# A change to a kernel

A Trainium2 kernel in raw Bass. Each change is traced through the code before it is run; then its result is given, and at the end why.

## The inputs

From the reference program:

~~~python
D_MODEL = 1024
BATCH = 1
SEQ = 512
DEPTH = 1
HEAD_DIM = 64
DIFF_HEADS = 4
DIFF_VDIM = 2 * HEAD_DIM
DIFF_WIDTH = DIFF_HEADS * DIFF_VDIM
DIL_HEADS = 4
DIL_WIDTH = DIL_HEADS * HEAD_DIM
DIL_WINDOWS = (128, 512, 2048)
DIL_DILATIONS = (1, 4, 16)
DIL_NKEYS = DIL_WINDOWS[0] // DIL_DILATIONS[0] + 1
MEM_HEADS = 4
MEM_WIDTH = MEM_HEADS * HEAD_DIM
N_MEM = 256
D_MIX = DIFF_WIDTH + DIL_WIDTH + MEM_WIDTH
C_DIFF_Q = 0
C_DIFF_K = C_DIFF_Q + DIFF_WIDTH
C_DIFF_V = C_DIFF_K + DIFF_WIDTH
C_DIL_Q = C_DIFF_V + DIFF_WIDTH
C_DIL_K = C_DIL_Q + DIL_WIDTH
C_DIL_V = C_DIL_K + DIL_WIDTH
C_MEM_Q = C_DIL_V + DIL_WIDTH
D_IN = C_MEM_Q + MEM_WIDTH
Q_BLOCK = 128
DIL_Q_BLOCK = 64
N_EXPERTS = 32
TOP_K = 4
D_FF = D_MODEL
SWIGLU_ALPHA = 1.702
SWIGLU_LIMIT = 7.0
MOE_BLOCK = 256
NORM_EPS = 1e-5
kernel_name = "hymba_diff_dilated_mem_moe_block"
_drawn_inputs = setup_inputs
def setup_inputs(seed: int = 0) -> dict:
    key = jax.random.key(seed)
    ks = jax.random.split(key, 18)
    f32 = jnp.float32
    def nrm(k, shape, scale):
        return jax.random.normal(k, shape, f32) * scale
    return {
        "x": nrm(ks[0], (BATCH, SEQ, D_MODEL), 1.0),
        "mem": nrm(ks[1], (BATCH, N_MEM, D_MODEL), 1.0),
        "attn_norm_g": 1.0 + nrm(ks[2], (DEPTH, D_MODEL), 0.02),
        "mem_norm_g": 1.0 + nrm(ks[3], (DEPTH, D_MODEL), 0.02),
        "w_in": nrm(ks[4], (DEPTH, D_MODEL, D_IN), D_MODEL ** -0.5),
        "diff_lambda_qk": nrm(ks[5], (DEPTH, 4, HEAD_DIM), 0.1),
        "diff_subln_g": 1.0 + nrm(ks[6], (DEPTH, DIFF_VDIM), 0.02),
        "w_mem_kv": nrm(ks[7], (DEPTH, D_MODEL, 2 * MEM_WIDTH), D_MODEL ** -0.5),
        "w_out": nrm(ks[8], (DEPTH, D_MIX, D_MODEL), D_MIX ** -0.5),
        "ffn_norm_g": 1.0 + nrm(ks[9], (DEPTH, D_MODEL), 0.02),
        "w_router": nrm(ks[10], (DEPTH, D_MODEL, N_EXPERTS), D_MODEL ** -0.5),
        "b_router": nrm(ks[11], (DEPTH, N_EXPERTS), 0.01),
        "w_gate_up": nrm(ks[12], (DEPTH, N_EXPERTS, D_MODEL, 2 * D_FF), D_MODEL ** -0.5),
        "b_gate_up": nrm(ks[13], (DEPTH, N_EXPERTS, 2 * D_FF), 0.01),
        "w_down": nrm(ks[14], (DEPTH, N_EXPERTS, D_FF, D_MODEL), D_FF ** -0.5),
        "b_down": nrm(ks[15], (DEPTH, N_EXPERTS, D_MODEL), 0.01),
        "final_norm_g": 1.0 + nrm(ks[16], (D_MODEL,), 0.02),
    }
def setup_inputs(seed=0):
    import zlib
    import numpy as np
    out = dict(_drawn_inputs(seed))
    spreads = {}
    factors = {'mem_norm_g': 6.366,
     'b_gate_up': 23.871,
     'b_down': 27.567,
     'final_norm_g': 8.171,
     'diff_lambda_qk': 3.029,
     'diff_subln_g': 6.07,
     'ffn_norm_g': 3.053,
     'b_router': 4.22}
    for name, (base, spread) in spreads.items():
        noise = np.random.default_rng([zlib.crc32(name.encode()), seed]).standard_normal(out[name].shape)
        drawn = base * np.exp(spread * noise) if base else spread * noise
        out[name] = __import__('jax').numpy.asarray(drawn.astype(out[name].dtype))
    for name, factor in factors.items():
        out[name] = (out[name] * factor).astype(out[name].dtype)
    return out
~~~

## The kernel

This version passes the check below. Parts that the changes do not touch are left out, as marked.

~~~python
import math
from contextlib import ExitStack
import numpy as np
import concourse.bass as bass
from concourse import mybir
F32 = mybir.dt.float32
F32R = mybir.dt.float32r
I32 = mybir.dt.int32
U32 = mybir.dt.uint32
ALU = mybir.AluOpType
ACT = mybir.ActivationFunctionType
AX_X = mybir.AxisListType.X
P = 128
D = 1024
KT = D // P
S = 512
NT = S // P
MEM = 256
DH = 64
HEADS = 4
DIL = ((128, 1), (512, 4), (2048, 16))
E = 32
TOPK = 4
FF = 1024
LIMIT = 7.0
ALPHA = 1.702
SIG_LIMIT = 1.0 / (1.0 + math.exp(-ALPHA * LIMIT))
EPS = 1e-5
LAM_INIT = 0.8 - 0.6 * math.exp(-0.3 * 0)
SCALE = DH ** -0.5
NEG = -1e30
UC = 512
HALF = KT // 2 * UC
PHASE_A_UNITS = 8
MAX_BLOCKS = 48
MAX_LOOPS = 46
# ... lines 37 to 43 stand in the diff
    slopes = [2.0 ** (-8.0 * (i + 1) / 8) for i in range(8)]
    out = np.full((8, P, S), NEG, np.float32)
    for h in range(HEADS):
        out[h] = np.where(dist >= 0, -slopes[2 * h] * dist / SCALE, NEG)
        count = sum(((dist % r == 0) & (dist <= w)).astype(int) for w, r in DIL) * (dist >= 0)
# ... lines 49 to 51 left out
def constants():
    c = np.zeros((P, N_CONST), np.float32)
    p = np.arange(P)
    c[:, C_IDENT:C_IDENT + P] = np.eye(P)
    c[:, C_TRI:C_TRI + P] = p[:, None] < p[None, :]
    c[:, C_ONES:C_ONES + P] = 1.0
# ... lines 58 to 63 stand in the diff
    short = [[(kind, p, qb) for kind in ("dil", "mem") for p in range(2)] for qb in range(NT)]
    tasks = diff[:14] + [("mix", 0, 0), ("mix", 0, 1)] + diff[14:] + [("mix", 0, 2)]
    tasks += short[0][:2] + [("mix", 0, 3)] + short[0][2:]
    for qb in range(1, NT):
        tasks += short[qb][:1] + [("mix", 1, qb - 1)] + short[qb][1:]
    return tasks + [None, ("mix", 1, NT - 1)]
def hymba_layer(nc, x, mem, attn_norm_g, mem_norm_g, w_in, diff_lambda_qk, diff_subln_g, w_mem_kv,
                w_out, ffn_norm_g, w_router, b_router, w_gate_up, b_gate_up, w_down, b_down,
                final_norm_g, const, postab, out):
# ... lines 73 to 75 left out
    h_dram = nc.dram_tensor("normed_rows", (S, D), F32).ap()
    y_dram = nc.dram_tensor("expert_rows", (TOPK * S, D), F32).ap()
    y_tiles = y_dram.rearrange("(t p r) d -> t p r d", p=P, r=TOPK)
# ... lines 79 to 85 left out
    with ExitStack() as ctx:
        def sb(name, shape, dt):
            return ctx.enter_context(nc.sbuf_tensor(name, shape, dt))
        def sem(name):
            return ctx.enter_context(nc.semaphore(name))
        raw = sb("raw", [P, 6, HALF], F32)
        w_hi = sb("w_hi", [P, 4, HALF], F32R)
        w_lo = sb("w_lo", [P, 4, HALF], F32R)
        R = sb("turned", [P, 2 * KT * S], F32R)
        F = sb("arena", [P, 15360], F32)
        cst = sb("cst", [P, N_CONST], F32)
        gains = sb("gains", [P, 3 * KT + 1], F32)
        stat = sb("stat", [P, 8, 8], F32)
        nrm = sb("nrm", [P, 4, 16], F32)
        lamw = sb("lamw", [P, 8], F32)
        gu_psum = ctx.enter_context(nc.psum_tensor("gu_bank", [P, 4 * 512], F32))
        psum = [gu_psum[:, i * 512:(i + 1) * 512] for i in range(4)]
        turn_psum = ctx.enter_context(nc.psum_tensor("turn_bank", [P, 2 * 512], F32))
# ... lines 104 to 109 stand in the diff
        ones = cst[:, C_ONES:C_ONES + P]
        iota = cst[:, C_IOTA:C_IOTA + P]
        g_attn, g_mem, g_ffn = (gains[:, i * KT:(i + 1) * KT] for i in range(3))
        g_mix = gains[:, 3 * KT:3 * KT + 1]
        act_hi = R[:, 0:KT * S].rearrange("p (k s) -> p k s", k=KT)
        act_lo = R[:, KT * S:].rearrange("p (k s) -> p k s", k=KT)
        xr = F[:, 0:4096].rearrange("p (t d) -> p t d", t=NT)
        x1 = [F[:, d0:d0 + D] for d0 in (2 * D, 3 * D, 0, D)]
        mr = F[:, 4096:6144].rearrange("p (t d) -> p t d", t=2)
        junk = F[:, 13312:14336]
        lam_in = F[:, 14336:14592].rearrange("p (a d) -> p a d", a=4)
        gain_rows = F[0:3 * KT + 1, 14592:14592 + P]
        qk = F[:, 0:7168].rearrange("p (i s) -> p i s", i=14)
        dil_v = F[:, 7168:8192].rearrange("p (t n) -> p t n", t=NT)
        mem_v = F[:, 8192:8704].rearrange("p (t n) -> p t n", t=2)
# ... lines 125 to 134 left out
        def small(n):
            at[0] += n
            assert at[0] <= 12288
            return F[:, at[0] - n:at[0]]
# ... lines 139 to 142 left out
        ntop = small(NT)
        gate_e = small(NT * TOPK).rearrange("p (t k) -> p t k", t=NT)
        gate_s = small(NT)
        picked = small(NT * TOPK * E).rearrange("p (t k e) -> p t k e", t=NT, k=TOPK)
        picked_slot = F[:, 9728:10240].rearrange("p (t k e) -> p t k e", t=NT, k=TOPK)
        chosen = small(NT * E).rearrange("p (t e) -> p t e", t=NT)
        n_blk = small(E)
        cum = small(4 * E).rearrange("p (i e) -> p i e", i=2)
        b_start = small(E)
        slots = small(NT * E).rearrange("p (t e) -> p t e", t=NT)
        slot_f = small(NT * TOPK)
        slot_i = small(NT * TOPK).bitcast(I32)
        loc_i = small(NT * TOPK).bitcast(I32)
        blk_i = small(NT * TOPK).bitcast(I32)
# ... lines 157 to 162 stand in the diff
        blk_hot = F[:, 8192:10496].rearrange("p (i j b) -> p i j b", i=NT * TOPK, j=3)
        e_cmp = F[:, 8192:9728].rearrange("p (b e) -> p b e", b=MAX_BLOCKS)
        tabs = F[:, 14336:14336 + 8 * MAX_BLOCKS].rearrange("p (i b) -> p i b", i=8)
        tok_f, gate_t, exp_f, idle_f = (tabs[:, i, :] for i in range(4))
        y_row_i = tabs[:, 4, :].bitcast(I32)
        tok_i = tabs[:, 5, :].bitcast(I32)
        exp_i = tabs[:, 6, :].bitcast(I32)
# ... lines 170 to 186 stand in the diff
        raw_in = [sem(f"raw_in{i}") for i in range(6)]
        hi_ready, lo_ready, half_used = sem("hi_ready"), sem("lo_ready"), sem("half_used")
        dve_seq = sem("dve_seq")
        squares = sem("squares")
        normed = sem("normed")
        turn_in, turn_hi, turn_lo = sem("turn_in"), sem("turn_hi"), sem("turn_lo")
        proj_in, proj_out = sem("proj_in"), sem("proj_out")
        lam_dots, lam_exp, lam_ready = sem("lam_dots"), sem("lam_exp"), sem("lam_ready")
        sc_ready, max_done, exp_done, prob_ready = (
            sem(n) for n in ("sc_ready", "max_done", "exp_done", "prob_ready"))
        pt_in, pt_out, mix_lo, pv_done, out_done, rows_normed = (
            sem(n) for n in ("pt_in", "pt_out", "mix_lo", "pv_done", "out_done", "rows_normed"))
        x_again, wo_in, wo_done = [sem(f"x_again{i}") for i in range(2)], sem("wo_in"), sem("wo_done")
        rows_out = sem("rows_out")
        router_in, g_row_in = sem("router_in"), sem("g_row_in")
        ht_in, ht_out, lg_in, lg_out = sem("ht_in"), sem("ht_out"), sem("lg_in"), sem("lg_out")
        top_ready, gates_e = sem("top_ready"), sem("gates_e")
# ... lines 204 to 216 stand in the diff
        third_back = [sem(f"third_back{t}") for t in range(NT)]
        last_back = [sem(f"last_back{t}") for t in range(NT)]
        out_sent = sem("out_sent")
        tasks = attention_tasks()
        real = {t: i for i, t in enumerate(t for t in tasks if t and t[0] != "mix")}
# ... lines 222 to 228 left out
        def is_real(t):
            return t is not None and t[0] != "mix"
# ... lines 231 to 256 left out
        BANK, BEFORE, last = {}, {}, {}
# ... lines 258 to 273 left out
        def wait_out(eng, j):
            t, k, c = OUTS[j]
            if t == NT - 1:
                eng.wait_ge(half_used, 12 + 2 * k + c + 1)
            else:
                eng.wait_ge(wo_in, sum(o[0] < NT - 1 for o in OUTS[:j + 1]))
        def wait_tile(eng, n):
            if TILES[n][5]:
                eng.wait_ge(half_used, 2 * TILES[n][0] + 2)
            else:
                eng.wait_ge(proj_in, sum(not t[5] for t in TILES[:n + 1]))
        GU, DN = KT, KT // 2
# ... lines 286 to 289 left out
        def _(sp):
            sp.dma_start(mr, mem_rows).then_inc(mem_in, 16)
            sp.dma_start(cst[:, :], const).then_inc(const_in, 16)
            for i, g in enumerate((attn_norm_g, mem_norm_g, ffn_norm_g)):
                sp.dma_start(gain_rows[i * KT:(i + 1) * KT, :], g.rearrange("o (k p) -> (o k) p", p=P)).then_inc(gains_in, 16)
            sp.dma_start(gain_rows[3 * KT:, :], diff_subln_g).then_inc(gains_in, 16)
            def first_phase(half):
                u, k0 = (half // 2, half % 2 * (KT // 2)) if half < 12 else out_halves[half - 12]
                sp.dma_start(raw[:, half % 4, :].rearrange("p (k n) -> p k n", k=KT // 2),
                             phase_a[u][:, k0:k0 + KT // 2, :]).then_inc(raw_in[half % 4], 16)
# ... lines 300 to 309 left out
            sp.dma_start(F[:, 2 * D:4 * D].rearrange("p (t d) -> p t d", t=2), x_rows[:, 0:2, :]).then_inc(x_again[0], 16)
            sp.wait_ge(pt_in, turned[("mix", 0, NT - 1)] + 1)
            sp.dma_start(F[:, 0:2 * D].rearrange("p (t d) -> p t d", t=2), x_rows[:, 2:4, :]).then_inc(x_again[1], 16)
# ... lines 313 to 318 left out
            def down(e, j, i, free):
                sp.wait_ge(lo_ready, free)
                sp.dma_start(raw[:, i % 6, :].rearrange("p (k n) -> p k n", k=2),
                             dn_dram[bass.ds(e, 1), :, 2 * j:2 * j + 2, :]
# ... lines 323 to 327 left out
            gate_up(0, 4, 4)
            gate_up(0, 5, 5)
            for t in (0, 2, 3):
                sp.wait_ge(normed, 6 + t + 1)
# ... lines 332 to 361 stand in the diff
                sp.wait_ge(lo_ready, split[t])
                sp.dma_start(back[:, t, :].rearrange("p (r d) -> p r d", r=2), y_tiles[t][:, 0:2, :]).then_inc(pair_back[t], 16)
            sp.wait_ge(lo_ready, split[5])
            sp.sem_inc(tail_go, 1)
            sp.wait_ge(y_sent, later)
            for t in range(NT):
                sp.dma_start(third[t], y_tiles[t][:, 2, :]).then_inc(third_back[t], 16)
            sp.wait_ge(y_sent, last)
            for t in range(NT):
                sp.dma_start(fourth[t], y_tiles[t][:, 3, :]).then_inc(last_back[t], 16)
            for t in range(NT):
                sp.wait_ge(fin_out, t + 1)
                sp.dma_start(out_rows[:, t, :], x1[t]).then_inc(out_sent, 16)
# ... lines 375 to 377 left out
        def _(pool):
            pool.dma_start(lam_in, diff_lambda_qk.to_broadcast([P, 4, DH])).then_inc(lam_in_s, 16)
            pool.wait_ge(exp_done, NR)
            pool.dma_start(w_rt, w_router[0].rearrange("(k p) e -> p k e", p=P)).then_inc(router_in, 16)
            pool.dma_start(br_row, b_router).then_inc(router_in, 16)
# ... lines 383 to 391 stand in the diff
                pool.tensor_copy(idx_gather, tok_i[:, column]).then_inc(idx_ready, 1)
                pool.wait_ge(idx_ready, n)
                pool.sem_inc(gather_go, 1)
# ... lines 395 to 410 stand in the diff
                pool.tensor_copy(idx_scatter, y_row_i[:, bass.ds(b, 1)]).then_inc(idx_ready, 1)
                pool.wait_ge(idx_ready, copied)
                pool.wait_ge(y_free, rows)
                pool.sem_inc(scatter_go, 1)
                pool.indirect_dma_start(y_dram, bass.IndirectOffsetOnAxis(idx_scatter, 0), y_row, None,
                                        bounds_check=TOPK * S - 1, oob_is_err=False).then_inc(y_sent, 16)
# ... lines 417 to 425 stand in the diff
            pool.wait_ge(h_in, loops * 16 + 32)
        @block.scalar
        def _(a):
            def hi(half, slot, raw_ap, raw_sem, value):
                a.wait_ge(raw_sem, value)
                if not isinstance(half, int) or half >= 4:
                    a.wait_ge(half_used, half - 3)
                a.activation(w_hi[:, slot, :], raw_ap, ACT.Copy).then_inc(hi_ready, 1)
            def hi_a(half):
                hi(half, half % 4, raw[:, half % 4, :], raw_in[half % 4], 16 * (half // 4 + 1))
            def hi_m(i, b=None):
                half, value = 16 + i, raw_value(i)
                hi(half if b is None else (b - 1) * 12 + half, half % 4, raw[:, i % 6, :],
                   raw_in[i % 6], value if b is None else (b - 1) * 32 + value)
# ... lines 440 to 463 left out
            def proj_evac(n, dst, width):
                wait_tile(a, n)
                a.activation(dst, psum[proj_bank(n)][:, 0:width], ACT.Copy).then_inc(proj_out, 1)
# ... lines 467 to 470 left out
            for k in range(KT):
                a.wait_ge(turn_in, KT + k + 1)
# ... lines 473 to 483 left out
            for i in range(STEPS):
# ... lines 485 to 489 left out
                if t is not None:
# ... lines 491 to 497 left out
                    else:
# ... lines 499 to 502 left out
                        a.activation(pt[:, r % 2, 0:heads, 0:n], pair_turn[:, 0:heads, 0:n], ACT.Copy).then_inc(pt_out, 1)
                t = task(i)
                if is_real(t):
# ... lines 506 to 509 left out
                    if t[0] == "mem":
                        if r >= 2:
                            a.wait_ge(pt_in, turned_index(r - 2) + 1)
                        for j in range(2):
                            ins = a.activation(probs[:, r % 2, j, 0:n], pair_sc[:, r % 2, j, 0:n], ACT.Exp,
                                               bias=st[:, 2 + j:3 + j], scale=SCALE, accum_out=st[:, 4 + j:5 + j])
                        ins.then_inc(exp_done, 1)
                    else:
                        for j in range(2):
                            ins = a.activation(probs[:, r % 2, j, 0:n], probs[:, r % 2, j, 0:n], ACT.Exp,
                                               bias=st[:, 2 + j:3 + j], accum_out=st[:, 4 + j:5 + j])
                        ins.then_inc(exp_done, 1)
            for t in range(NT):
                a.wait_ge(wo_done, X1_DONE[t])
                a.wait_ge(squares, 6 + t)
                mean_square(x1[t], t)
            for t in range(NT):
                for q in range(2):
                    i = 2 * t + q
                    a.wait_ge(ht_in, i + 1)
                    if t >= 2:
                        a.wait_ge(lg_in, t - 1)
                    a.activation(hT[:, t % 2, 4 * q:4 * q + 4, :],
                                 psum[i % 4][:, :].rearrange("p (k s) -> p k s", k=4), ACT.Copy).then_inc(ht_out, 1)
                hi_m(t)
            a.wait_ge(top_ready, 1)
# ... lines 536 to 541 stand in the diff
                             psum[6 + q][:, :].rearrange("p (k s) -> p k s", k=4), ACT.Copy).then_inc(xhi_ready, 1)
            def turn_act(q, n):
# ... lines 544 to 554 stand in the diff
                a.wait_ge(y_sent, sent)
                for c in range(2):
                    ins = a.activation(y_row[:, c * 512:(c + 1) * 512], psum[4 + c][:, :], ACT.Copy,
                                       scale=gate_t[:, column])
                ins.then_inc(y_free, 1)
# ... lines 560 to 579 stand in the diff
                hi_m(i)
            for i in range(GU, GU + 3):
                hi_m(i)
# ... lines 583 to 591 stand in the diff
                turn_act(0, b)
# ... lines 593 to 606 stand in the diff
            y_out(b * 12 + (16 + GU + DN), bass.ds(b, 1), b * 16 + 16)
            for t in range(NT):
                a.wait_ge(fin_sum, 3 * NT + t + 1)
                a.activation(back[:, t, 0:D], x1[t], ACT.Square, scale=1.0 / math.sqrt(D),
                             accum_out=nrm[:, 0, t:t + 1]).then_inc(squares, 1)
        @block.vector
        def _(v):
            seq = [0]
            def link(ins):
                seq[0] += 1
                ins.then_inc(dve_seq, 1)
                v.wait_ge(dve_seq, seq[0])
# ... lines 619 to 627 left out
            def lo(half, slot, raw_ap):
                v.wait_ge(hi_ready, half + 1)
                v.tensor_tensor(w_lo[:, slot, :], raw_ap, w_hi[:, slot, :].bitcast(F32),
                                ALU.subtract).then_inc(lo_ready, 1)
# ... lines 632 to 638 left out
            v.tensor_scalar(g_mix, g_mix, 1.0 - LAM_INIT, None, ALU.mult).then_inc(gains_ready, 1)
# ... lines 640 to 642 left out
            for t in range(2):
                v.tensor_scalar(mr[:, t, :], mr[:, t, :], nrm[:, 1, t:t + 1], None, ALU.mult).then_inc(normed, 1)
            lo_a(0)
            lo_a(1)
            for k in range(KT):
                v.wait_ge(turn_hi, k + 1)
                v.scalar_tensor_tensor(out=act_lo[:, k, 0:MEM], in0=psum[k][:, 0:MEM], scalar=g_mem[:, k:k + 1],
                                       in1=act_hi[:, k, 0:MEM].bitcast(F32), op0=ALU.mult,
                                       op1=ALU.subtract).then_inc(turn_lo, 1)
# ... lines 652 to 658 left out
            for t in range(NT):
                v.tensor_scalar(xr[:, t, :], xr[:, t, :], nrm[:, 1, t:t + 1], None, ALU.mult).then_inc(normed, 1)
# ... lines 661 to 665 left out
            for k in range(KT):
                v.wait_ge(turn_hi, KT + k + 1)
                v.scalar_tensor_tensor(out=act_lo[:, k, :], in0=psum[k][:, :], scalar=g_attn[:, k:k + 1],
                                       in1=act_hi[:, k, :].bitcast(F32), op0=ALU.mult,
                                       op1=ALU.subtract).then_inc(turn_lo, 1)
# ... lines 671 to 673 left out
            def soft(t):
# ... lines 675 to 678 left out
                if t[0] == "mem":
                    link(v.tensor_reduce(st[:, 0:2], pair_sc[:, r % 2, :, 0:n], AX_X, ALU.max))
                    v.tensor_scalar(st[:, 2:4], st[:, 0:2], -SCALE, None, ALU.mult).then_inc(max_done, 1)
# ... lines 682 to 689 left out
                v.tensor_scalar(st[:, 2:4], st[:, 0:2], -1.0, None, ALU.mult).then_inc(max_done, 1)
            def combine(t):
# ... lines 692 to 702 left out
                v.scalar_tensor_tensor(out=p1, in0=p2, scalar=st[:, 7:8], in1=p1, op0=ALU.mult,
                                       op1=ALU.add).then_inc(prob_ready, 1)
            mixes = [0]
            def finish(t):
                if t[0] == "mix":
# ... lines 708 to 712 left out
                    v.scalar_tensor_tensor(out=act_lo[part], in0=src, scalar=g_mix if t[1] == 0 else 1.0,
                                           in1=act_hi[part].bitcast(F32), op0=ALU.mult,
                                           op1=ALU.subtract).then_inc(mix_lo, 1)
# ... lines 716 to 720 left out
                if kind != "diff":
                    rows = qk[:, (8 if kind == "dil" else 12) + h, qb * P:(qb + 1) * P]
                    v.tensor_tensor(rows.rearrange("p (j d) -> p j d", j=2), o[:, 0:P].rearrange("p (j d) -> p j d", j=2),
                                    stat[:, r % 8, 6:8].unsqueeze(2).to_broadcast([P, 2, DH]),
                                    ALU.mult).then_inc(out_done, 1)
# ... lines 726 to 735 left out
                rows = qk[:, 0:HEADS, qb * P:(qb + 1) * P]
                v.tensor_tensor(rows, rows, nrm[:, 1, qb * HEADS:(qb + 1) * HEADS].unsqueeze(2)
                                .to_broadcast([P, HEADS, P]), ALU.mult).then_inc(rows_normed, 1)
            def add_residual(j):
# ... lines 740 to 744 left out
                v.tensor_tensor(half_row, psum[BANK["out", j]], half_row, ALU.add).then_inc(wo_done, 1)
# ... lines 746 to 762 left out
            for t in range(NT):
                v.scalar_tensor_tensor(out=xn[:, t, :], in0=x1[t], scalar=nrm[:, 1, t:t + 1], in1=g_row,
                                       op0=ALU.mult, op1=ALU.mult).then_inc(normed, 1)
# ... lines 766 to 772 left out
            v.tensor_scalar(ntop, top[:, :, 0], -1.0, None, ALU.mult).then_inc(top_ready, 1)
# ... lines 774 to 778 left out
            v.tensor_tensor(chosen, chosen, picked[:, :, 3, :], ALU.add).then_inc(chosen_ready, 1)
# ... lines 780 to 820 left out
            link(v.tensor_reduce(exp_f, e_cmp, AX_X, ALU.add))
            link(v.tensor_scalar(exp_f, exp_f, float(E - 1), None, ALU.min))
            link(v.tensor_copy(exp_i, exp_f))
            link(v.tensor_scalar(n_blk[:, 0:1], b_end[:, E - 1:E], 1.0, None, ALU.subtract))
            link(v.tensor_copy(loops_i, n_blk[:, 0:1]))
            pairs = NT * TOPK
            link(v.tensor_tensor(blk_hot[:, :, 2, :], blocks.unsqueeze(1).to_broadcast([P, pairs, MAX_BLOCKS]),
                                 blk_f.unsqueeze(2).to_broadcast([P, pairs, MAX_BLOCKS]), ALU.is_equal))
            v.tensor_tensor(blk_hot[:, :, 1, :], blk_hot[:, :, 2, :],
                            gate_e.rearrange("p t k -> p (t k)").unsqueeze(2).to_broadcast([P, pairs, MAX_BLOCKS]),
                            ALU.mult)
            v.tensor_tensor(blk_hot[:, :, 0, :], blk_hot[:, :, 2, :],
                            y_at.unsqueeze(2).to_broadcast([P, pairs, MAX_BLOCKS]), ALU.mult)
            for i in range(4):
# ... lines 835 to 840 stand in the diff
            link(v.tensor_scalar(idle_f, tok_f, 0.0, float(NO_ROW), ALU.is_equal, ALU.mult))
            link(v.scalar_tensor_tensor(out=tok_f, in0=tok_f, scalar=-1.0, in1=idle_f, op0=ALU.add, op1=ALU.add))
# ... lines 843 to 848 stand in the diff
                                hx[:, 4 * q:4 * q + 4, :].bitcast(F32), ALU.subtract).then_inc(xlo_ready, 1)
            def turn_act(q, n):
# ... lines 851 to 879 stand in the diff
                    lo_m(GU + i, b)
                turn_act(0, b * 2 - 1)
# ... lines 882 to 892 stand in the diff
            turn_act(0, b * 2 + 1)
            turn_act(1, b * 2 + 2)
            for r in range(TOPK):
                for t in range(NT):
# ... lines 897 to 904 left out
                    rows = third[t] if r == 2 else fourth[t] if r == 3 else back[:, t, r * D:(r + 1) * D]
                    v.tensor_tensor(x1[t], x1[t], rows, ALU.add).then_inc(fin_sum, 1)
            v.wait_ge(gf_in, 16)
            for pair in range(2):
                v.wait_ge(squares, 10 + 2 * pair + 2)
                rsqrt(2, 2 * pair)
                for t in (2 * pair, 2 * pair + 1):
                    v.scalar_tensor_tensor(out=x1[t], in0=x1[t], scalar=nrm[:, 1, t:t + 1], in1=g_final,
                                           op0=ALU.mult, op1=ALU.mult).then_inc(fin_out, 1)
        @block.tensor
        def _(pe):
            def three(bank, a, b, first=False, last=False):
# ... lines 917 to 926 stand in the diff
                u, width, turned_out, c0, s0, is_last = TILES[n]
                bank = psum[proj_bank(n)][:, 0:width]
                for k in range(KT) if part is None else range(part * (KT // 2), (part + 1) * (KT // 2)):
                    half = 2 * u + k // 4
                    at0 = k % 4 * UC + c0
                    if k % 4 == 0:
                        pe.wait_ge(lo_ready, half + 1)
                    if turned_out:
                        ins = three(bank, w_part(half % 4, at0, at0 + P),
                                    (act_hi[:, k, s0:s0 + width], act_lo[:, k, s0:s0 + width]), k == 0, k == KT - 1)
                    else:
                        ins = three(bank, (act_hi[:, k, s0:s0 + P], act_lo[:, k, s0:s0 + P]),
                                    w_part(half % 4, at0, at0 + width), k == 0, k == KT - 1)
                    if is_last and k == 3:
                        ins.then_inc(half_used, 1)
                if part != 0:
                    ins.then_inc(half_used if is_last else proj_in, 1)
            def project_out(j):
# ... lines 945 to 948 left out
                for kk in range(4):
                    rows = (slice(None), 4 * k + kk, slice(t * P, (t + 1) * P))
                    ins = three(psum[BANK["out", j]], (act_hi[rows], act_lo[rows]),
                                w_part(half % 4, kk * UC, (kk + 1) * UC), kk == 0, kk == 3)
                ins.then_inc(half_used if t == NT - 1 else wo_in, 1)
# ... lines 954 to 962 left out
            pe.transpose(psum[0][:, 0:3 * KT + 1], gain_rows, ident[0:3 * KT + 1, 0:3 * KT + 1]).then_inc(gains_turned, 1)
# ... lines 964 to 969 left out
            pe.wait_ge(turn_lo, KT)
# ... lines 971 to 978 left out
            pe.wait_ge(turn_lo, 2 * KT)
# ... lines 980 to 984 left out
            for i in range(ALL_STEPS):
                t = task(i)
                if is_real(t):
# ... lines 988 to 998 left out
                    for j in range(2):
                        rows = slice(j * DH, (j + 1) * DH)
# ... lines 1001 to 1004 left out
                if t is not None:
                    ti = turned[t]
                    if ti >= 1:
                        pe.wait_ge(pt_out, ti)
                        before = by_turn[ti - 1]
                        if before[0] == "mix":
                            pe.wait_ge(mix_lo, NT * before[1] + before[2] + 1)
# ... lines 1012 to 1048 left out
            for t in range(NT):
                pe.wait_ge(normed, 6 + t + 1)
                for q in range(2):
# ... lines 1052 to 1057 left out
                    ins.then_inc(ht_in, 1)
# ... lines 1059 to 1061 left out
                pe.matmul(psum[4 + t][:, 0:E], ones[0:1, :], br_row, start=False, stop=True).then_inc(lg_in, 1)
            pe.wait_ge(chosen_ready, 1)
            for t in range(NT):
                bank = psum[0][:, t * E:(t + 1) * E]
# ... lines 1066 to 1068 left out
            for t in range(NT):
                ins = pe.matmul(psum[0][:, NT * E:(NT + 1) * E], ones, chosen[:, t, :], start=t == 0, stop=t == NT - 1)
            ins.then_inc(rank_in, 1)
            for i in range(NT * TOPK):
                if i % 4 == 0:
                    pe.wait_ge(hot_ready, i // 4 + 1)
                ins = pe.matmul(psum[1][:, 0:2 * MAX_BLOCKS], lane_hot[:, i, :],
                                blk_hot[:, i, 0:2, :].rearrange("p j b -> p (j b)"),
                                start=i == 0, stop=i == NT * TOPK - 1)
            ins.then_inc(tab_in, 1)
            def half_in(i, b):
                half = 16 + i
                pe.wait_ge(lo_ready, half + 1 if b is None else (b - 1) * 12 + (half + 1))
                return half % 4
# ... lines 1083 to 1090 stand in the diff
                    ins = pe.transpose(psum[6 + k // 4][:, k % 4 * P:(k % 4 + 1) * P],
                                       h_row[:, k * P:(k + 1) * P], ident)
                ins.then_inc(xtp_done, 1)
            def turn_acts(n):
                pe.wait_ge(act_ready, n)
                for k in range(KT):
                    ins = pe.transpose(psum[6 + k // 4][:, k % 4 * P:(k % 4 + 1) * P],
                                       act[:, k * P:(k + 1) * P], ident)
                ins.then_inc(atp_done, 1)
            def down(j, i, b):
                slot = half_in(i, b)
                for kk in range(2):
# ... lines 1103 to 1140 stand in the diff
_INS = ["x", "mem", "attn_norm_g", "mem_norm_g", "w_in", "diff_lambda_qk", "diff_subln_g", "w_mem_kv", "w_out",
        "ffn_norm_g", "w_router", "b_router", "w_gate_up", "b_gate_up", "w_down", "b_down", "final_norm_g"]
def kernel(**inputs):
    import concourse.bacc as bacc
    from concourse.bass_utils import run_bass_kernel_spmd
# ... lines 1146 to 1153 left out
    args.append(nc.dram_tensor("out_0_dram", (1, S, D), F32, kind="ExternalOutput").ap())
# ... lines 1155 to 1157 left out
~~~

## The check

Each version is built for the chip and then run in the instruction-level simulator with its race detector on. The run must end, and the outputs must be finite and agree with the reference within bounds. A version can fail by a data race, a semaphore race, a deadlock, NaN or inf, wrong values, a read of memory that it has not written, or a refusal by the build. The simulator fills memory that was never written with NaN and refuses most reads of bytes that still belong to an earlier tile.

## Change 1, to the kernel above

~~~diff
--- before.py
+++ after.py
@@ -37,7 +37,8 @@
 NO_ROW = 2 * TOPK * S
 C_IDENT, C_TRI, C_ONES, C_IOTA = 0, P, 2 * P, 3 * P
 C_TOK = 4 * P
-N_CONST = C_TOK + NT
+C_ROWMOD = C_TOK + NT
+N_CONST = C_ROWMOD + 1
 def position_tables():
     p = np.arange(P)[:, None]
     dist = p - (np.arange(S)[None, :] - (S - P))
@@ -58,6 +59,7 @@
     c[:, C_IOTA:C_IOTA + P] = p[None, :]
     for t in range(NT):
         c[:, C_TOK + t] = TOPK * (t * P + p) + 1
+    c[:, C_ROWMOD] = p % E
     return c
 def attention_tasks():
     diff = [("diff", h, qb) for qb in range(NT) for h in range(HEADS)]
@@ -104,6 +106,7 @@
         psum += [turn_psum[:, i * 512:(i + 1) * 512] for i in range(2)]
         psum += [ctx.enter_context(nc.psum_tensor(f"bank{i}", [P, 512], F32))[:, :] for i in (6, 7)]
         pair_sc = gu_psum[:, :].rearrange("p (r j s) -> p r j s", r=2, j=2)
+        part_banks = [gu_psum[:, 2 * 512:], turn_psum[:, :], gu_psum[:, 0:2 * 512], gu_psum[:, 2 * 512:]]
         pair_turn = turn_psum[:, :].rearrange("p (j s) -> p j s", j=2)
         ident = cst[:, C_IDENT:C_IDENT + P]
         tri = cst[:, C_TRI:C_TRI + P]
@@ -157,6 +160,7 @@
         loc_f = small(NT * TOPK)
         blk_f = small(NT * TOPK)
         br_row = small(E)[0:1, :]
+        gate_map = small(NT * E).rearrange("p (t e) -> p t e", t=NT)
         lower = small(NT * TOPK * TOPK).rearrange("p (t k j) -> p t k j", t=NT, k=TOPK)
         y_at = small(NT * TOPK)
         lane_hot = F[:, 12288:14336].rearrange("p (i s) -> p i s", i=NT * TOPK)
@@ -170,17 +174,21 @@
         loops_i = tabs[:, 7, 0:1].bitcast(I32)
         idx_gather = F[:, 15000:15001].bitcast(I32)
         idx_scatter = F[:, 15001:15002].bitcast(I32)
-        bias_rows = F[:, 8192:8192 + 3 * FF]
-        bias_row = F[0:1, 11264:11264 + 3 * FF]
+        bias_in = F[:, 6144:6144 + FF]
+        b_dn = F[0:E, 7168:7168 + D]
+        gates_turned = F[0:E, 5120:5120 + S]
         h_row = F[:, 4096:5120]
-        y_row = F[:, 5120:6144]
-        up_t, act = F[:, 6144:7168], F[:, 7168:8192]
-        g_final = F[:, 8192:9216]
+        act = F[:, 5120:6144]
+        y_row = F[:, 6144:7168]
+        up_t, sig_t = F[:, 7168:8192], F[:, 8192:9216]
+        g_final = F[:, 9728:10752]
         back = raw[:, 0:NT, :]
         third = [raw[:, 4 + t // 2, t % 2 * D:(t % 2 + 1) * D] for t in range(NT)]
         fourth = [F[:, 4096 + t * D:4096 + (t + 1) * D] for t in range(NT)]
         hx, lx = (R[:, i * D:(i + 1) * D].rearrange("p (k s) -> p k s", k=KT) for i in (0, 1))
         ha, la = (R[:, i * D:(i + 1) * D].rearrange("p (k s) -> p k s", k=KT) for i in (2, 3))
+        bias = R[:, 4 * D:5 * D]
+        pick = R[:, 7 * D:7 * D + P]
         gains_turned, gains_ready = sem("gains_turned"), sem("gains_ready")
         const_in, gains_in, mem_in, x_in, pos_in, lam_in_s = (
             sem(n) for n in ("const_in", "gains_in", "mem_in", "x_in", "pos_in", "lam_in_s"))
@@ -204,13 +212,15 @@
         gather_go, scatter_go = sem("gather_go"), sem("scatter_go")
         chosen_ready, rank_in, hot_ready, tab_in, tab_ready = (
             sem(n) for n in ("chosen_ready", "rank_in", "hot_ready", "tab_in", "tab_ready"))
-        bias_in, spread_go, bias_ready, banks_open, gu_seeded, y_seeded = (
-            sem(n) for n in ("bias_in", "spread_go", "bias_ready", "banks_open", "gu_seeded", "y_seeded"))
+        bias_in_s, bias_ready = sem("bias_in_s"), sem("bias_ready")
         idx_ready, h_in, y_sent = (sem(n) for n in ("idx_ready", "h_in", "y_sent"))
         xtp_done, xhi_ready, xlo_ready = sem("xtp_done"), sem("xhi_ready"), sem("xlo_ready")
         atp_done, ahi_ready, alo_ready = sem("atp_done"), sem("ahi_ready"), sem("alo_ready")
-        up_ready, prod_ready, sig_ready, act_ready = (
-            sem(n) for n in ("up_ready", "prod_ready", "sig_ready", "act_ready"))
+        pick_ready = sem("pick_ready")
+        map_ready, map_in, map_out, part_in, part_added = (
+            sem(n) for n in ("map_ready", "map_in", "map_out", "part_in", "part_added"))
+        gu_done, up_ready, prod_ready, sig_ready, act_ready = (
+            sem(n) for n in ("gu_done", "up_ready", "prod_ready", "sig_ready", "act_ready"))
         y_free = sem("y_free")
         gf_in, fin_sum, fin_out, tail_go = sem("gf_in"), sem("fin_sum"), sem("fin_out"), sem("tail_go")
         pair_back = [sem(f"pair_back{t}") for t in range(NT)]
@@ -332,30 +342,20 @@
                 sp.dma_start(h_dram[t * P:(t + 1) * P, :], xn[:, t, :]).then_inc(rows_out, 16)
             gate_up(0, 6, 6, 17)
             gate_up(0, 7, 7, 18)
-            def biases(e_gu, e_y):
-                sp.dma_start(bias_row[:, 0:2 * FF], b_gate_up[0][e_gu, :]).then_inc(bias_in, 16)
-                sp.dma_start(bias_row[:, 2 * FF:3 * FF], b_down[0][e_y, :]).then_inc(bias_in, 16)
             sp.wait_ge(tab_ready, 1)
-            biases(slice(0, 1), slice(0, 1))
             loops = sp.value_load(loops_i[0:1, :], min_val=E - 1, max_val=MAX_LOOPS)
             with sp.Fori(1, loops + 1) as b:
                 before, e = (sp.value_load(exp_i[0:1, bass.ds(b + i, 1)], min_val=0, max_val=E - 1)
                              for i in (-1, 0))
-                sp.wait_ge(bias_ready, b)
-                biases(bass.ds(e, 1), bass.ds(before, 1))
                 for k in range(GU):
                     gate_up(e, k, GU + k, b * 12 + (7 + k))
                 for j in range(DN):
                     down(before, j, 2 * GU + j, b * 12 + (7 + GU + j))
             e = sp.value_load(exp_i[0:1, bass.ds(loops, 1)], min_val=0, max_val=E - 1)
-            sp.wait_ge(bias_ready, loops + 1)
-            biases(bass.ds(e, 1), bass.ds(e, 1))
             for j in range(DN):
                 down(e, j, GU + j, loops * 12 + (19 + j))
-            seeds, early, later = (sp.snap(n) for n in (loops + 2, loops * 16, loops * 16 + 16))
+            early, later = sp.snap(loops * 16), sp.snap(loops * 16 + 16)
             last, split = sp.snap(loops * 16 + 32), [sp.snap(loops * 12 + (23 + n)) for n in range(6)]
-            sp.wait_ge(gu_seeded, seeds)
-            sp.dma_start(g_final, final_norm_g.unsqueeze(0).to_broadcast([P, D])).then_inc(gf_in, 16)
             sp.wait_ge(y_sent, early)
             sp.sem_inc(tail_go, 1)
             for t in range(NT):
@@ -383,9 +383,17 @@
             pool.dma_start(g_row, ffn_norm_g.to_broadcast([P, D])).then_inc(g_row_in, 16)
             pool.wait_ge(normed, 6 + 2)
             pool.dma_start(h_dram[P:2 * P, :], xn[:, 1, :]).then_inc(y_sent, 16)
-            pool.wait_ge(tab_ready, 1)
             pool.wait_ge(rows_out, 16 * (NT - 1))
             pool.wait_ge(y_sent, 16)
+            pool.wait_ge(ht_in, 2 * NT)
+            for g in range(2):
+                for i in range(2):
+                    r0 = (2 * g + i) * E
+                    pool.dma_start(bias_in[r0:r0 + E, :].rearrange("e (c n) -> e c n", c=2),
+                                   b_gate_up[0].rearrange("e (c g n) -> g e c n", c=2, g=2)[g]).then_inc(bias_in_s, 16)
+            pool.dma_start(b_dn, b_down[0]).then_inc(bias_in_s, 16)
+            pool.wait_ge(tab_ready, 1)
+            pool.dma_start(g_final, final_norm_g.unsqueeze(0).to_broadcast([P, D])).then_inc(gf_in, 16)
             loops = pool.value_load(loops_i[0:1, :], min_val=E - 1, max_val=MAX_LOOPS)
             def gather(column, n):
                 n = n if isinstance(n, int) else pool.snap(n)
@@ -395,16 +403,9 @@
                 pool.indirect_dma_start(h_row, None, h_dram,
                                         bass.IndirectOffsetOnAxis(idx_gather, 0),
                                         bounds_check=S - 1, oob_is_err=False).then_inc(h_in, 16)
-            def spread(n_in):
-                pool.wait_ge(bias_in, n_in)
-                pool.sem_inc(spread_go, 1)
-                pool.partition_broadcast(bias_rows, bias_row).then_inc(bias_ready, 1)
             gather(slice(0, 1), 1)
-            spread(32)
             pool.wait_ge(xtp_done, 1)
             gather(slice(1, 2), 2)
-            pool.wait_ge(gu_seeded, 1)
-            spread(64)
             def scatter(b, n_idx):
                 copied, rows, sent = pool.snap(n_idx), pool.snap(b + 2), pool.snap(b * 16 + 16)
                 pool.wait_ge(y_sent, sent)
@@ -417,9 +418,6 @@
             with pool.Fori(1, loops + 1) as b:
                 pool.wait_ge(xtp_done, b + 1)
                 gather(bass.ds(b + 1, 1), b * 2 + 1)
-                pool.wait_ge(gu_seeded, b + 1)
-                pool.wait_ge(y_seeded, b)
-                spread(b * 32 + 64)
                 scatter(b - 1, b * 2 + 2)
             scatter(loops, loops * 2 + 3)
             pool.wait_ge(y_sent, loops * 16 + 32)
@@ -536,6 +534,8 @@
             for t in range(NT):
                 a.activation(gate_e[:, t, :], top[:, t, 0:TOPK], ACT.Exp, bias=ntop[:, t:t + 1],
                              accum_out=gate_s[:, t:t + 1]).then_inc(gates_e, 1)
+            a.wait_ge(map_in, 1)
+            a.activation(gates_turned, psum[7][0:E, :], ACT.Copy).then_inc(map_out, 1)
             def turn_x(q, n):
                 a.wait_ge(xtp_done, n)
                 a.activation(hx[:, 4 * q:4 * q + 4, :],
@@ -544,11 +544,9 @@
                 a.wait_ge(atp_done, n)
                 a.activation(ha[:, 4 * q:4 * q + 4, :],
                              psum[6 + q][:, :].rearrange("p (k s) -> p k s", k=4), ACT.Copy).then_inc(ahi_ready, 1)
-            def sigmoid(n, turns=None):
+            def sigmoid(n):
                 a.wait_ge(prod_ready, n)
-                if turns is not None:
-                    a.wait_ge(atp_done, turns)
-                a.activation(act, gu_psum[:, :].rearrange("p (i two) -> p two i", two=2)[:, 0, :], ACT.Sigmoid,
+                a.activation(sig_t, gu_psum[:, :].rearrange("p (i two) -> p two i", two=2)[:, 0, :], ACT.Sigmoid,
                              scale=ALPHA).then_inc(sig_ready, 1)
             def y_out(used, column, sent):
                 a.wait_ge(half_used, used)
@@ -560,20 +558,6 @@
             a.wait_ge(tab_ready, 1)
             a.sem_inc(y_free, 1)
             loops = a.value_load(loops_i[0:1, :], min_val=E - 1, max_val=MAX_LOOPS)
-            def seed_gu(n, read=None):
-                a.wait_ge(bias_ready, n)
-                if read is not None:
-                    a.wait_ge(sig_ready, read)
-                banks, rows = (z.rearrange("p (i two) -> p two i", two=2) for z in (gu_psum[:, :], bias_rows[:, 0:2 * FF]))
-                a.activation(banks[:, 0, :], rows[:, 0, :], ACT.Copy)
-                a.activation(banks[:, 1, :], rows[:, 1, :], ACT.Copy, bias=1.0).then_inc(gu_seeded, 1)
-            def seed_y(n, read=None):
-                a.wait_ge(bias_ready, n)
-                if read is not None:
-                    a.wait_ge(y_free, read)
-                a.activation(turn_psum[:, :], bias_rows[:, 2 * FF:3 * FF], ACT.Copy).then_inc(y_seeded, 1)
-            a.wait_ge(banks_open, 1)
-            seed_gu(1)
             turn_x(0, 1)
             turn_x(1, 1)
             for i in range(4, GU):
@@ -583,9 +567,7 @@
             sigmoid(1)
             turn_x(0, 2)
             turn_x(1, 2)
-            seed_gu(2, 1)
             hi_m(GU + 3)
-            seed_y(2)
             with a.Fori(1, loops + 1) as b:
                 for i in range(4, 7):
                     hi_m(GU + i, b)
@@ -593,14 +575,12 @@
                 turn_act(1, b)
                 for i in range(7, 12):
                     hi_m(GU + i, b)
-                sigmoid(b + 1, b)
+                sigmoid(b + 1)
                 turn_x(0, b + 2)
                 turn_x(1, b + 2)
-                seed_gu(b + 2, b + 1)
                 for i in range(12, 16):
                     hi_m(GU + i, b)
                 y_out(b * 12 + (16 + GU), bass.ds(b - 1, 1), b * 16)
-                seed_y(b + 2, b + 1)
             b = loops
             turn_act(0, b + 1)
             turn_act(1, b + 1)
@@ -835,6 +815,8 @@
                 v.tensor_tensor(lane_hot[:, 4 * i:4 * i + 4, :], iota.unsqueeze(1).to_broadcast([P, 4, P]),
                                 loc_f[:, 4 * i:4 * i + 4].unsqueeze(2).to_broadcast([P, 4, P]),
                                 ALU.is_equal).then_inc(hot_ready, 1)
+            link(v.tensor_tensor(picked, picked, gate_e.unsqueeze(3).to_broadcast([P, NT, TOPK, E]), ALU.mult))
+            v.tensor_reduce(gate_map, picked.rearrange("p t k e -> p t e k"), AX_X, ALU.add).then_inc(map_ready, 1)
             v.wait_ge(tab_in, 1)
             link(v.tensor_copy(tok_f, psum[1][:, 0:MAX_BLOCKS]))
             link(v.tensor_copy(gate_t, psum[1][:, MAX_BLOCKS:2 * MAX_BLOCKS]))
@@ -843,6 +825,17 @@
             link(v.tensor_copy(y_row_i, tok_f))
             v.tensor_scalar(tok_i, y_row_i, 2, None, ALU.arith_shift_right).then_inc(tab_ready, 1)
             v.wait_ge(tab_ready, 1)
+            for t in range(NT):
+                v.wait_ge(part_in, t + 1)
+                v.tensor_tensor(x1[t], x1[t], part_banks[t], ALU.add).then_inc(part_added, 1)
+            v.wait_ge(bias_in_s, 80)
+            v.wait_ge(half_used, 16)
+            up_bias = bias_in.rearrange("p (i two) -> p two i", two=2)[:, 1, :]
+            link(v.tensor_scalar(up_bias, up_bias, 1.0, None, ALU.add))
+            link(v.tensor_copy(bias, bias_in))
+            for r0 in (E, 3 * E):
+                v.tensor_tensor(bias[r0:r0 + E, :], bias_in[r0:r0 + E, :], bias[r0:r0 + E, :].bitcast(F32),
+                                ALU.subtract).then_inc(bias_ready, 1)
             def turn_x(q, n):
                 v.wait_ge(xhi_ready, n)
                 v.tensor_tensor(lx[:, 4 * q:4 * q + 4, :], psum[6 + q][:, :].rearrange("p (k s) -> p k s", k=4),
@@ -851,29 +844,36 @@
                 v.wait_ge(ahi_ready, n)
                 v.tensor_tensor(la[:, 4 * q:4 * q + 4, :], psum[6 + q][:, :].rearrange("p (k s) -> p k s", k=4),
                                 ha[:, 4 * q:4 * q + 4, :].bitcast(F32), ALU.subtract).then_inc(alo_ready, 1)
-            def clamp(n, used):
-                v.wait_ge(half_used, used)
+            def choose(into, ready, column):
+                v.tensor_scalar(into, cst[:, C_ROWMOD:C_ROWMOD + 1].to_broadcast([P, P]), exp_f[:, column], None,
+                                ALU.is_equal).then_inc(ready, 1)
+            def clamp(n):
+                v.wait_ge(gu_done, n)
                 pairs = gu_psum[:, :].rearrange("p (i two) -> p two i", two=2)
                 v.tensor_scalar(up_t, pairs[:, 1, :], 1.0 + LIMIT, 1.0 - LIMIT, ALU.min, ALU.max).then_inc(up_ready, 1)
                 v.wait_ge(up_ready, n)
                 v.scalar_tensor_tensor(out=up_t, in0=pairs[:, 0, :], scalar=LIMIT, in1=up_t, op0=ALU.min,
                                        op1=ALU.mult).then_inc(prod_ready, 1)
-            def activate(n):
+            def activate(n, turns):
                 v.wait_ge(sig_ready, n)
-                v.scalar_tensor_tensor(out=act, in0=act, scalar=SIG_LIMIT, in1=up_t, op0=ALU.min,
+                if turns is not None:
+                    v.wait_ge(atp_done, turns)
+                v.scalar_tensor_tensor(out=act, in0=sig_t, scalar=SIG_LIMIT, in1=up_t, op0=ALU.min,
                                        op1=ALU.mult).then_inc(act_ready, 1)
             loops = v.value_load(loops_i[0:1, :], min_val=E - 1, max_val=MAX_LOOPS)
+            choose(pick, pick_ready, slice(0, 1))
             turn_x(0, 1)
             turn_x(1, 2)
             for i in range(4, GU):
                 lo_m(i)
             for i in range(GU, GU + 2):
                 lo_m(i)
-            clamp(1, 16 + GU)
+            clamp(1)
+            choose(pick, pick_ready, slice(1, 2))
             lo_m(GU + 2)
             turn_x(0, 3)
             turn_x(1, 4)
-            activate(1)
+            activate(1, None)
             lo_m(GU + 3)
             with v.Fori(1, loops + 1) as b:
                 for i in range(4, 7):
@@ -882,11 +882,12 @@
                 turn_act(1, b * 2)
                 for i in range(7, 11):
                     lo_m(GU + i, b)
-                clamp(b + 1, b * 12 + (12 + GU))
+                clamp(b + 1)
+                choose(pick, pick_ready, bass.ds(b + 1, 1))
                 lo_m(GU + 11, b)
                 turn_x(0, b * 2 + 3)
                 turn_x(1, b * 2 + 4)
-                activate(b + 1)
+                activate(b + 1, b)
                 for i in range(12, 16):
                     lo_m(GU + i, b)
             b = loops
@@ -917,10 +918,6 @@
                 pe.matmul(bank, a[0], b[0], start=first, stop=False)
                 pe.matmul(bank, a[0], b[1], start=False, stop=False)
                 return pe.matmul(bank, a[1], b[0], start=False, stop=last)
-            def three_onto(bank, a, b):
-                pe.matmul(bank, a[0], b[0], start=False, stop=False, skip_group_check=True)
-                pe.matmul(bank, a[0], b[1], start=False, stop=False, skip_group_check=True)
-                return pe.matmul(bank, a[1], b[0], start=False, stop=False, skip_group_check=True)
             def w_part(slot, c0, c1):
                 return w_hi[:, slot, c0:c1], w_lo[:, slot, c0:c1]
             def project(n, part=None):
@@ -1083,8 +1080,16 @@
             def gate_up(k, i, b):
                 slot = half_in(i, b)
                 for c in range(4):
-                    ins = three_onto(psum[c], (hx[:, k, :], lx[:, k, :]), w_part(slot, c * 512, (c + 1) * 512))
+                    ins = three(psum[c], (hx[:, k, :], lx[:, k, :]), w_part(slot, c * 512, (c + 1) * 512),
+                                first=k == 0)
                 ins.then_inc(half_used, 1)
+            def gu_bias(n_pick):
+                pe.wait_ge(pick_ready, n_pick)
+                for c in range(4):
+                    rows = slice(c % 2 * 2 * E, (c % 2 + 1) * 2 * E)
+                    ins = pe.matmul(psum[c], pick[rows, :], bias[rows, c // 2 * 512:(c // 2 + 1) * 512],
+                                    start=False, stop=True)
+                ins.then_inc(gu_done, 1)
             def turn_rows(n_h):
                 pe.wait_ge(h_in, n_h)
                 for k in range(KT):
@@ -1103,38 +1108,53 @@
                     k = 2 * j + kk
                     for c in range(2):
                         at0 = kk * D + c * 512
-                        ins = three_onto(psum[4 + c], (ha[:, k, :], la[:, k, :]), w_part(slot, at0, at0 + 512))
+                        ins = three(psum[4 + c], (ha[:, k, :], la[:, k, :]),
+                                    w_part(slot, at0, at0 + 512), first=k == 0, last=k == KT - 1)
                 ins.then_inc(half_used, 1)
-            pe.wait_ge(tab_ready, 1)
-            pe.wait_ge(hi_ready, 17)
-            for c in range(6):
-                ins = pe.matmul(psum[c], act_hi[:, 0, 0:P], w_hi[:, 0, 0:512], start=True, stop=True)
-            ins.then_inc(banks_open, 1)
+            pe.wait_ge(map_ready, 1)
+            for t in range(NT):
+                ins = pe.transpose(psum[7][0:E, t * P:(t + 1) * P], gate_map[:, t, :], ident)
+            ins.then_inc(map_in, 1)
+            pe.wait_ge(bias_in_s, 80)
+            pe.wait_ge(map_out, 1)
+            for t in range(NT):
+                if t == 2:
+                    pe.wait_ge(tab_ready, 1)
+                if t == 3:
+                    pe.wait_ge(part_added, 1)
+                for c in range(2):
+                    ins = pe.matmul(part_banks[t][:, c * 512:(c + 1) * 512], gates_turned[:, t * P:(t + 1) * P],
+                                    b_dn[:, c * 512:(c + 1) * 512], start=True, stop=True)
+                ins.then_inc(part_in, 1)
             turn_rows(16)
-            pe.wait_ge(gu_seeded, 1)
+            pe.wait_ge(part_added, NT)
             pe.wait_ge(xlo_ready, 1)
             for k in range(GU):
                 if k == 4:
                     pe.wait_ge(xlo_ready, 2)
                 gate_up(k, k, None)
+            pe.wait_ge(bias_ready, 2)
+            gu_bias(1)
             turn_rows(32)
+            pe.wait_ge(tab_ready, 1)
             loops = pe.value_load(loops_i[0:1, :], min_val=E - 1, max_val=MAX_LOOPS)
             with pe.Fori(1, loops + 1) as b:
-                pe.wait_ge(gu_seeded, b + 1)
+                pe.wait_ge(sig_ready, b)
                 pe.wait_ge(xlo_ready, b * 2 + 2)
                 for k in range(GU):
                     gate_up(k, GU + k, b)
                     if k == 2:
                         turn_acts(b)
+                gu_bias(b + 1)
                 pe.wait_ge(alo_ready, b * 2)
                 turn_rows(b * 16 + 32)
-                pe.wait_ge(y_seeded, b)
+                pe.wait_ge(y_free, b)
                 for j in range(DN):
                     down(j, 2 * GU + j, b)
             b = loops
             pe.wait_ge(xlo_ready, b * 2 + 4)
             turn_acts(b + 1)
-            pe.wait_ge(y_seeded, b + 1)
+            pe.wait_ge(y_free, b + 1)
             pe.wait_ge(alo_ready, b * 2 + 2)
             for j in range(DN):
                 down(j, GU + j, b + 1)
~~~

### Trace

1. The diff, hunk by hunk.
- Constants: `C_ROWMOD` adds one column, `p % E`, to `cst`.
- `part_banks`: bank pairs 2-3, 4-5, 0-1, 2-3.
- `gate_map`: 128 more words of `small`.
- Arena: `bias_in` 6144:7168, `b_dn` 7168:8192 on 32 rows, `gates_turned` 5120:5632 on 32 rows, `act` 5120:6144, `y_row` 6144:7168, `up_t`, `sig_t`, `g_final` 9728:10752; `bias` and `pick` in `R`.
- Semaphores: the seed semaphores go; `map_*`, `part_*`, `pick_ready`, `gu_done`, `bias_in_s` come.
- SP: bias loads and the `g_final` load go. Pool: five bias loads and `g_final` come, `spread` goes.
- ACT: copies `gates_turned`, loses the seeds; `sigmoid` writes `sig_t`.
- DVE: `gate_map`, residual additions, bias split, `choose`, `activate` with `atp_done`.
- PE: one-hot bias matmuls, gate-map transposes, down-bias matmuls.

2. Is the bias layout right? With `"e (c g n) -> g e c n"`, bank `2c+g` finds its 512 values at column block `c` of row group `g`. `gu_bias` for bank 3 takes rows 64:128 and columns 512:1024, so g=1, c=1: right. Rows 0:32 and 64:96 hold the rounded part; `for r0 in (E, 3 * E)` puts the remainder in 32:64 and 96:128. `p % E == exp_f` picks both rows. The +1.0 on odd columns precedes the split. The operand starts at partition 0 or 64 with K=64, which fits the 32-aligned row groups.

3. Is `pick` overwritten early? PE waits `pick_ready` 1, then `gu_done` becomes 1; `clamp(1)` waits 1, and only then `choose` for column 1 raises `pick_ready` to 2. In trip b PE waits b+1 and `choose` then reaches b+2, reading column b+1. At b=46 that is column 47 of 48. This closes.

4. Do accumulation groups open and close in order? `three(..., first=k == 0)` opens banks 0-3, and `gu_bias` closes them with `start=False, stop=True`. The next opening waits `sig_ready` b, which follows `prod_ready`, so DVE and ACT have both read. The first opening waits `part_added` 4. Down banks 4-5 wait `y_free` b: the initial increment gives 1 for b=1, and `y_out` in trip b gives b+1. After 46 trips PE waits 47, which the last trip supplies. This closes. No DVE or ACT write seeds PSUM any more.

5. Can the down-bias partial sums collide? PE t=0 takes banks 2-3, t=1 takes 4-5. t=2 takes 0-1 after `tab_ready`, when the table in bank 1 has been copied. t=3 reuses 2-3 after `part_added` 1. DVE reads `part_banks[t]` after `part_in` t+1. Bank 7 is transposed into, read by ACT, and reused only after `map_out`. Each DVE addition has one PSUM input. No bank is shared at one time.

6. Is there a wait cycle at start? DVE raises `map_ready` and then waits `tab_in`; PE's table matmuls precede its `map_ready` wait. PE at t=2 waits `tab_ready`, which needs nothing later from PE. Pool's bias loads wait on `rows_out`, `y_sent` and `ht_in`, all met earlier. `bias_in_s` gets five increments of 16, which is exactly the 80 awaited. No cycle appears.

7. Are reused arena bytes free? `b_dn` becomes `up_t` only after `clamp(1)`, behind `gu_done`, which PE raises after its down-bias matmuls. `act` over `gates_turned` comes after the same point. `bias_in` becomes `y_row` in the loop, after `bias_ready` reached PE. `g_final` waits `tab_ready`, so DVE has finished `picked_slot` and PE has finished `blk_hot`. `gate_e` is live together with `blk_hot` (8192:10496) and must lie above it; `gate_map` lies over a thousand words further, above 10752. The start of `small` is in left-out lines, so its total cannot be formed.

8. What stands in 4096:8192 when the new tiles are first written? The definition of `xn` is in left-out lines. Its 4096 words cannot share `x1` (0:4096), and `raw` and the weight halves are being filled in that phase. The new wait `pool.wait_ge(ht_in, 2 * NT)`, the transposes' signal, before loads into 6144:8192 points to `xn` at 4096:8192. Then `xn[:, 1, :]` is 5120:6144, which contains `gates_turned`.

9. Who still reads that row? Pool stores it by `pool.dma_start(h_dram[P:2 * P, :], xn[:, 1, :]).then_inc(y_sent, 16)`. Pool itself waits `rows_out` 48 and `y_sent` 16 before its loads, so `bias_in` and `b_dn` are ordered after all stores. The overwrite at 5120 is issued by ACT: `a.wait_ge(map_in, 1)` then `a.activation(gates_turned, ...)`.

10. Does `map_in` carry that store's completion? `map_in` follows PE's transposes after `map_ready`, and `map_ready` follows DVE's gate product. PE waits `bias_in_s`, a new signal that does carry `y_sent`, only after raising `map_in`. ACT's last printed waits before the copy, apart from `map_in`, are `ht_in`, `lg_in`, `top_ready` and those in `hi_m`. Those order the transposes' reads of `xn` but not the DMA's read. The Trainium skill's page on DMA makes the full completion increment the proof that a transfer is over. The DVE lines 780-820 are left out; no printed wait of DVE, PE or ACT on `y_sent` precedes the copy. In time the DMA started much earlier and would normally have finished, but no printed line orders it.

11. Are the remaining DVE accesses ordered? `sig_t` is read by `activate(n)` after `sig_ready` n, and the next `sigmoid` waits `prod_ready` n+1, raised after that read in DVE's queue. `act` is rewritten after `atp_done` b. The in-place +1.0 step and the copy into `bias` carry `link`, and `bias` waits `half_used` 16, so the old projection operands are finished with. These close.

12. The arithmetic agrees with the reference: down bias is added once as gates times `b_down`, and idle blocks carry gate zero. Counts, banks and loop waits close. The one unclosed place is ACT's first write of `gates_turned` over the second `xn` row, against Pool's store of that row. It rests on the inferred position of `xn`, with left-out lines able to place it elsewhere or add a wait. The forecast is a data race, with a pass the main alternative.

Verdict before the run: it fails with a data race (chance of passing: 42 in 100).

### Result

The version failed with a data race.

~~~text
RaceCondition: Single-core race (core 0)
WRITE(arena) without proper synchronization with prior op READ(arena) that updates y_sent to 16, but this WRITE only waited on y_sent >= 0. The prior op is SDMA packets on SWDGE queue 0 (qPoolDynamic) engines 0,1,2,3,4,5,6,7,8,9,10,11,12,13,14,15 (#4 on engine 0).
Prior Instruction I-366 :  PL DMACopy wait:S[normed]>=8 out=[dt.float32@normed_rows_set+131072:[[1024, 128], [1, 1024]]] in=[dt.float32@arena_set+5120:[[15360, 128], [1, 1024]]] queue=qPoolDynamic mode=Copy oob_is_err=True cce_op=AluOpType.bypass single_packet=False ant_dge_precooked=False  update:S[y_sent]+=16
Current Instruction I-888 : ACT Activation wait:S[map_in]>=1 out=[dt.float32@arena_set+5120:[[15360, 32], [1, 512]]] in=[dt.float32@bank7_set:[[512, 32], [1, 512]], 0, 1, 0] func=ActivationFunctionType.Copy  update:S[map_out]++1
~~~

## Trying a fix

Steps 8 to 10 found it: I-366 is Pool's store of `xn[:, 1, :]` from arena 5120, and I-888 is ACT's `gates_turned` copy, ordered only by `map_in`. A repair can supply `y_sent` 16 before that copy; ACT, the first overwriter, is the narrowest place.

~~~diff
--- before.py
+++ after.py
@@ -535,4 +535,5 @@
                 a.activation(gate_e[:, t, :], top[:, t, 0:TOPK], ACT.Exp, bias=ntop[:, t:t + 1],
                              accum_out=gate_s[:, t:t + 1]).then_inc(gates_e, 1)
+            a.wait_ge(y_sent, 16)
             a.wait_ge(map_in, 1)
             a.activation(gates_turned, psum[7][0:E, :], ACT.Copy).then_inc(map_out, 1)
~~~

The full 16 shows that Pool's store has finished reading 5120:6144. Later `y_sent` increments come from scatters that Pool issues after its own wait for 16, so the new wait is free of a semaphore race. Pool issues the store after `normed` 8 and needs nothing from this copy, so no cycle appears. The later writes of `act` follow `map_out`. The main risk is a second fault that the first one hid, in left-out arena positions or in values. Chance of passing: 77 in 100.

The patched version passed the check.

The run confirms that ACT's wait removes the reported race and that the build, the end of the run and the values hold in the check; the patched version was not run on a chip. The patch cures the fault. The copy, and ACT's work after it, now wait for Pool's store. Raising `map_in` after PE's `bias_in_s` wait would also order the copy, but behind the five bias loads as well. Placing `gates_turned` on words that no open DMA reads would be a repair too, without this wait.

## Why change 1 failed

The deciding rule is the Trainium skill's DMA page: only the full completion increment tells that a DMA is over. Before the change, arena words 5120:6144 next became `y_row`, first written in `y_out`, whose `a.wait_ge(y_sent, sent)` asks for 16 in the first trip. The change moved `y_row` away and left the new first writer without that wait.

A chip has the same unordered pair: a store that still reads its source when ACT writes can put gate values into `normed_rows`. The failing version was not run on a chip.

The trace in hindsight. Step 10 decided it, with steps 8 and 9. Step 8 guessed the place of `xn` because its definition is left out; the message confirms 5120 as the start of `xn[:, 1, :]`. Step 10 rested on the left-out DVE lines holding no `y_sent` wait; the message settles that ACT had none, direct or inherited. The patched version settles the open doubts of steps 7 and 8 about the `small` total and the reuse of the arena, for this check. The trace named no second fault, and the run of the patched version showed none.

To carry over. When a change gives arena bytes a new tile, list the DMAs that read or write the old tile as well as its compute accesses, and check that the new write stands behind a wait, direct or inherited through another signal, that carries each such DMA's full completion count.
